# A change to a kernel

A Trainium2 kernel in raw Bass. Each change is traced through the code before it is run; then its result is given, and at the end why.

## The inputs

From the reference program:

~~~python
D_MODEL = 1024
BATCH = 1
SEQ = 128
DEPTH = 1
DEC_BATCH = 1
DEC_SEQ = 512
PAST_LEN = 256
GRID_W = 64
ATT_WIDTH = D_MODEL // 2
CONV_WIDTH = D_MODEL - ATT_WIDTH
HEAD_DIM = 64
N_ATT_HEADS = ATT_WIDTH // HEAD_DIM
CONV_K = 3
WIN_ROWS_MAX = 8
WIN_COLS = 16
COL_BLOCK = 16
KEY_SPAN = COL_BLOCK + WIN_COLS
N_COL_BLOCKS = GRID_W // COL_BLOCK
CTX_Q_BLOCK = 128
N_GROUPS = 4
EXPERTS_PER_GROUP = 4
N_EXPERTS = N_GROUPS * EXPERTS_PER_GROUP
TOP_K = 2
D_EXPERT = D_MODEL // 4
ALPHA = (2 * DEPTH) ** 0.25
BETA = (8 * DEPTH) ** -0.25
LN_EPS = 1e-5
NEG_INF = -1e30
kernel_name = "hybrid_natten_shortconv_hmoe_diffusion_step"
_drawn_inputs = setup_inputs
def setup_inputs(seed: int = 0) -> dict:
    key = jax.random.key(seed)
    ks = jax.random.split(key, 22)
    D = D_MODEL
    mix = ATT_WIDTH + CONV_WIDTH
    def nrm(k, shape, s):
        return s * jax.random.normal(k, shape, jnp.float32)
    return {
        "x_prompt": nrm(ks[0], (BATCH, SEQ, D), 1.0),
        "x_sample": nrm(ks[1], (DEC_BATCH, DEC_SEQ, D), 1.0),
        "cache_k": nrm(ks[2], (DEC_BATCH, DEPTH, N_ATT_HEADS, PAST_LEN, HEAD_DIM), 1.0),
        "cache_v": nrm(ks[3], (DEC_BATCH, DEPTH, N_ATT_HEADS, PAST_LEN, HEAD_DIM), 1.0),
        "c": nrm(ks[4], (DEC_BATCH, D), 1.0),
        "c_ctx": nrm(ks[5], (D,), 1.0),
        "w_ada": nrm(ks[6], (DEPTH, D, 6 * D), 0.5 * D ** -0.5),
        "b_ada": nrm(ks[7], (DEPTH, 6 * D), 0.02),
        "w_in": nrm(ks[8], (DEPTH, D, 3 * ATT_WIDTH + 3 * CONV_WIDTH), D ** -0.5),
        "conv_w": nrm(ks[9], (DEPTH, CONV_K, CONV_WIDTH), CONV_K ** -0.5),
        "rpb": nrm(ks[10], (DEPTH, N_ATT_HEADS, 2 * WIN_ROWS_MAX - 1, 2 * WIN_COLS - 1), 0.1),
        "w_out": nrm(ks[11], (DEPTH, mix, D), BETA * mix ** -0.5),
        "ln1_g": 1.0 + nrm(ks[12], (DEPTH, D), 0.02),
        "ln1_b": nrm(ks[13], (DEPTH, D), 0.02),
        "w_router_group": nrm(ks[14], (DEPTH, D, N_GROUPS), D ** -0.5),
        "b_router_group": nrm(ks[15], (DEPTH, N_GROUPS), 0.01),
        "w_router_expert": nrm(ks[16], (DEPTH, D, N_EXPERTS), D ** -0.5),
        "b_router_expert": nrm(ks[17], (DEPTH, N_EXPERTS), 0.01),
        "w_expert_in": nrm(ks[18], (DEPTH, N_EXPERTS, D, 2 * D_EXPERT), D ** -0.5),
        "w_expert_out": nrm(ks[19], (DEPTH, N_EXPERTS, D_EXPERT, D), BETA * D_EXPERT ** -0.5),
        "ln2_g": 1.0 + nrm(ks[20], (DEPTH, D), 0.02),
        "ln2_b": nrm(ks[21], (DEPTH, D), 0.02),
    }
def setup_inputs(seed=0):
    import zlib
    import numpy as np
    out = dict(_drawn_inputs(seed))
    spreads = {}
    factors = {'cache_k': 8.0,
     'cache_v': 6.845,
     'rpb': 64.0,
     'ln1_g': 2.789,
     'b_router_group': 159.06,
     'b_router_expert': 45.259,
     'ln2_g': 25.804,
     'ln2_b': 23.994,
     'ln1_b': 3.844}
    for name, (base, spread) in spreads.items():
        noise = np.random.default_rng([zlib.crc32(name.encode()), seed]).standard_normal(out[name].shape)
        drawn = base * np.exp(spread * noise) if base else spread * noise
        out[name] = __import__('jax').numpy.asarray(drawn.astype(out[name].dtype))
    for name, factor in factors.items():
        out[name] = (out[name] * factor).astype(out[name].dtype)
    return out
~~~

## The kernel

This version passes the check below. Parts that the changes do not touch are left out, as marked.

~~~python
import concourse.bass as bass
from concourse import mybir
from contextlib import ExitStack
def build(nc, ins, outs):
    fp32 = mybir.dt.float32
    fp32r = mybir.dt.float32r
    i32 = mybir.dt.int32
    ALU = mybir.AluOpType
    ACT = mybir.ActivationFunctionType
    AX = mybir.AxisListType
    NS = ins["x_sample"].shape[1]
    NP = ins["x_prompt"].shape[1]
    D = ins["x_sample"].shape[2]
    TOK = NS + NP
    P = 128
    KD = D // P
    NT = TOK // P
    TS = NS // P
    HEADS, PAST, DH = ins["cache_k"].shape[2:]
    AW = HEADS * DH
    HP = HEADS // 2
    GRID = 64
    ROWS = NS // GRID
    NB, CB, SPAN = 4, 16, 32
# ... lines 25 to 27 left out
    NE = ins["w_expert_in"].shape[1]
    NG = 4
    EG = NE // NG
    DE = ins["w_expert_out"].shape[2]
    CH = 512
# ... lines 33 to 35 left out
    CAP = P
    MORE = (2 * TOK) // CAP
    SLOTS = (NE + MORE) * CAP
# ... lines 39 to 42 left out
    TW = DR * SPAN
    UNITS = 2 * HP * NB
    NU = UNITS + 2
    C_ID, C_TRI, C_MASK = 0, P, 2 * P
    C_RANK = C_MASK + 3 * SPAN
    C_E128 = C_RANK + NG
    C_OVER = C_E128 + NE
# ... lines 50 to 56 stand in the diff
            return ctx.enter_context(nc.sbuf_tensor(name, shape, dt))
        def sem(name):
            return ctx.enter_context(nc.semaphore(name))
        act_hi = sb("act_hi", [P, KD * TOK], fp32r)
        act_lo = sb("act_lo", [P, KD * TOK], fp32r)
        w_hi = sb("w_hi", [P, 2, KD * CH], fp32r)
        w_lo = sb("w_lo", [P, 2, KD * CH], fp32r)
        raw = sb("raw", [P, 2, KD * CH])
        g1 = sb("g1", [P, NT * D])
        uni = sb("uni", [P, 11264])
        cond_r = sb("cond_r", [P, KD, 4], fp32r)
        const = sb("const", [P, C_END])
# ... lines 69 to 76 left out
        over_i = sb("over_i", [P, 1 + MORE], i32)
        over_col = sb("over_col", [P, 1], i32)
        slot_i = sb("slot_i", [P, 2, NT], i32)
        PS = ctx.enter_context(nc.psum_tensor("PS", [P, 8, 512], fp32))
        ones = rows
        ident = const[:, C_ID:C_ID + P]
        back = const[:, C_BACK:C_BACK + P]
        tri = const[:, C_TRI:C_TRI + P]
        mask3 = const[:, C_MASK:C_MASK + 3 * SPAN].rearrange("p (a k) -> p a k", a=3)
        def dram(name, shape, dt=fp32):
            return nc.dram_tensor(name, shape, dt, kind="Internal").ap()
        def dap(t, offset, pattern):
            return bass.AP(tensor=t.tensor, offset=offset, ap=pattern)
        v_dram = dram("v_scratch", (NS, AW))
        rp_dram = dram("rpb_padded", (HEADS * DR, RPW))
# ... lines 92 to 98 stand in the diff
        kT = g1[:, HP * TOK:2 * HP * TOK].rearrange("p (m t) -> p m t", m=HP)
        x1 = x_nat
        h_hi = act_hi[:, :].rearrange("p (k t) -> p k t", k=KD)
        h_lo = act_lo[:, :].rearrange("p (k t) -> p k t", k=KD)
        PADW = TOK + 8
        conv_y = uni[:, 0:4 * PADW].rearrange("p (m t) -> p m t", m=4)
        conv_o = uni[:, 4 * PADW:8 * PADW].rearrange("p (m t) -> p m t", m=4)
# ... lines 106 to 110 left out
        silu_t = uni[:, 9100:9100 + P]
# ... lines 112 to 117 left out
        prob = uni[:, 7760:7760 + 1024].rearrange("p (b n) -> p b n", b=2)
        prob_T = uni[:, 8784:8784 + 1024].rearrange("p (b n) -> p b n", b=2)
        att_o = uni[:, 9808:9808 + 1024].rearrange("p (b n c) -> p b n c", b=2, n=NB)
        gate_a = raw[:, 1, 0:2 * D].rearrange("p (j d) -> p j d", j=2)
        lin_a = raw[:, 1, 2 * D:4 * D].rearrange("p (j d) -> p j d", j=2)
        lin_b = [uni[:, 0:D], uni[:, 2 * D:3 * D]]
        ln1_g = uni[:, 3 * D:4 * D]
        ln1_b = uni[:, 4 * D:5 * D]
# ... lines 126 to 139 stand in the diff
        aT_lo = act_lo[:, 2 * D:2 * D + 4 * P].rearrange("p (b k t) -> p b k t", b=2, k=2)
        wo_hi = act_hi[:, 2560:2560 + 2 * D].rearrange("p (k n) -> p k n", k=2)
        wo_lo = act_lo[:, 2560:2560 + 2 * D].rearrange("p (k n) -> p k n", k=2)
        fin_v = raw[:, 0, :].rearrange("p (a d) -> p a d", a=4)
        fin_y = uni[:, 0:NT * 2 * D].rearrange("p (n a d) -> p n a d", n=NT, a=2)
# ... lines 145 to 159 left out
        NCH = NA + len(IN_N) + len(OUT_N)
# ... lines 161 to 168 left out
        E0 = 2 * NCH
        s_const = sem("const_loaded")
        s_small = sem("small_rows_loaded")
        s_silu = sem("silu_steps")
# ... lines 173 to 186 left out
        s_whi = sem("w_hi_ready")
        s_wlo = sem("w_lo_ready")
# ... lines 189 to 198 left out
        s_rpz = sem("rpb_pad_zeroed")
# ... lines 200 to 230 left out
        s_xn = sem("normed_ready")
        s_h2 = sem("h2_ready")
        s_h2s = [sem("h2_stored_0"), sem("h2_stored_1")]
        s_x1 = sem("x1_ready")
        s_plc = sem("pool_chain")
# ... lines 236 to 239 left out
        s_lg = sem("logits_sum_ready")
        s_one = sem("choices_ready")
# ... lines 242 to 251 stand in the diff
        s_hgt = sem("rows_transposed_for_expert")
        s_ghi = sem("gathered_hi_ready")
# ... lines 254 to 267 left out
        s_over = sem("overflow_table_ready")
# ... lines 269 to 300 left out
        def overflow_chunks(eng):
            eng.wait_ge(s_over, 1)
# ... lines 303 to 307 left out
        def _(sp):
            sp.dma_start(const[:, :], ins["const"]).then_inc(s_const, 16)
            def load_chunk(n):
                if n >= 2:
                    sp.wait_ge(s_wlo, 2 * (n - 1))
                sp.dma_start(raw_slot(n), chunk_src(*stream[n])).then_inc(s_raw[n % 2], 16)
# ... lines 314 to 318 left out
            sp.dma_start(x_nat[:, 0:TS, :], ins["x_sample"][0].rearrange("(t p) d -> p t d", p=P)).then_inc(s_x, 16)
            sp.dma_start(x_nat[:, TS, :], ins["x_prompt"][0]).then_inc(s_x, 16)
            for n in range(4, NCH):
                load_chunk(n)
            sp.wait_ge(s_wlo, 2 * (OUT_N[0] + 1))
            for b in range(2):
                sp.wait_ge(s_vout[b], 16 * (TS // 2))
            for n in range(NB):
                for j in range(2):
                    src = dap(v_dram, (j * 4 * GRID + KEY0[n]) * AW, [[GRID * AW, 4], [AW, SPAN], [1, AW]])
                    sp.dma_start(vblk[:, 2 * n + j, :], src).then_inc(s_vb, 16)
            sp.wait_ge(s_wlo, E0)
            sp.wait_ge(s_clo, 1)
            sp.wait_ge(s_mrd, 16)
# ... lines 333 to 335 left out
            sp.dma_start(ln1_g, dap(ins["ln1_g"], 0, [[0, P], [1, D]])).then_inc(s_vec[1], 16)
            sp.dma_start(ln1_b, dap(ins["ln1_b"], 0, [[0, P], [1, D]])).then_inc(s_vec[1], 16)
            mod_vector(gate_a[:, 0, :], 0, 0)
            mod_vector(lin_a[:, 0, :], 2, 0)
            sp.wait_ge(s_yz, 32)
            sp.wait_ge(s_o, NU)
            sp.wait_ge(s_kps, 1)
            sp.dma_start(x1[:, NT - 1, :], ins["x_prompt"][0]).then_inc(s_xr[1], 16)
            mod_vector(lin_b[0], 1, 0)
            sp.dma_start(x1[:, 0:TS, :], ins["x_sample"][0].rearrange("(t p) d -> p t d", p=P)).then_inc(s_xr[0], 16)
            def expert_in(e, slot):
                sp.wait_ge(s_wlo, e + E0 - 1)
                if isinstance(e, int) and e == 1:
                    sp.wait_ge(s_h2, NT)
# ... lines 350 to 356 stand in the diff
                             we_out[e].rearrange("(k p) n -> p k n", p=P)).then_inc(s_rawo[slot], 16)
            for b in range(2):
# ... lines 359 to 361 left out
            with sp.Fori(1, NE // 2) as i:
# ... lines 363 to 365 left out
            sp.wait_ge(s_wlo, E0 + NE - 1)
# ... lines 367 to 369 left out
            sp.dma_start(fin_v[:, 2, :], dap(ins["ln2_g"], 0, [[0, P], [1, D]])).then_inc(s_fv, 16)
            sp.dma_start(fin_v[:, 3, :], dap(ins["ln2_b"], 0, [[0, P], [1, D]])).then_inc(s_fv, 16)
            for n, t in enumerate(T_ORDER):
                sp.wait_ge(s_fin, n + 1)
                dst = outs["y_prompt"][0] if t == NT - 1 else outs["y_sample"][0][t * P:(t + 1) * P, :]
                sp.dma_start(dst, x1[:, t, :]).then_inc(s_done, 16)
            sp.wait_ge(s_done, 16 * NT)
            sp.wait_ge(s_cache, 32)
        @block.gpsimd
        def _(pool):
            nc.gpsimd.memset(rows[:, :], 0.0).then_inc(s_rpz, 1)
            nc.gpsimd.memset(rp_pad, 0.0).then_inc(s_rpz, 1)
            nc.gpsimd.memset(eps, EPS).then_inc(s_rpz, 1)
            pool.wait_ge(s_rpz, 3)
# ... lines 384 to 395 left out
            pool.wait_ge(s_rp, 32)
            for h in range(HEADS):
# ... lines 398 to 409 stand in the diff
            def load_bias(h):
                if h >= 2:
                    pool.wait_ge(s_nm, NB * (h - 1))
                for a in range(3):
                    src = dap(bias_dram, h * CB * 3 * TW + a * TW,
# ... lines 415 to 421 stand in the diff
            for h in range(HEADS):
                load_bias(h)
                if h == 2:
                    for j in range(2):
                        r0 = (NE + j * MORE // 2) * CAP
                        pool.dma_start(y_dram[r0:r0 + MORE // 2 * CAP, :].rearrange("(p a) d -> p (a d)", p=P),
                                       g1[:, :]).then_inc(s_yz, 16)
            for n, t in enumerate(T_ORDER):
                pool.wait_ge(s_xn, n + 1)
                nc.gpsimd.tensor_tensor(x1[:, t, :], x1[:, t, :], ln1_g, ALU.mult).then_inc(s_plc, 1)
                pool.wait_ge(s_h2, n + 1)
# ... lines 433 to 445 stand in the diff
            def gather(c, b, col):
                pool.indirect_dma_start(hg[:, b, :], None, h2_dram,
                                        bass.IndirectOffsetOnAxis(ap=col, axis=0)).then_inc(s_hg[b], 16)
            def store_rows(c):
                pool.wait_ge(s_ya, c + 1)
                pool.wait_ge(s_yd, c + 1)
                pool.dma_start(y_dram[c * CAP:(c + 1) * CAP, :], y_sb[:, c % 2, :]).then_inc(s_yst[c % 2], 16)
# ... lines 453 to 461 left out
            with pool.If(more > 0):
                with pool.Fori(0, more) as i:
                    pool.wait_ge(s_hgt, i + NE)
                    nc.gpsimd.tensor_copy(over_col[:, :], list_s[:, bass.ds(i + NE, 1)]).then_inc(s_ovc, 1)
                    with pool.If(more > 0):
                        pool.wait_ge(s_ovc, i + 1)
                    pool.indirect_dma_start(hg[:, 1, :], None, h2_dram,
                                            bass.IndirectOffsetOnAxis(ap=over_col[:, 0:1], axis=0)).then_inc(s_ovg, 16)
                    pool.wait_ge(s_ya, i + (NE + 1))
                    pool.wait_ge(s_yd, i + (NE + 1))
                    pool.dma_start(y_dram[bass.ds((i + NE) * CAP, CAP), :], y_sb[:, 1, :]).then_inc(s_ovs, 16)
                    pool.wait_ge(s_ovs, 16 * i + 16)
# ... lines 474 to 480 stand in the diff
                    pool.indirect_dma_start(fin_y[:, n, c, :], None, y_dram,
                                            bass.IndirectOffsetOnAxis(ap=slot_i[:, c, t:t + 1], axis=0)).then_inc(s_fy[n], 16)
            def gate_rows(n):
# ... lines 484 to 487 left out
                nc.gpsimd.tensor_tensor(y1, y1, fin_v[:, cond_of(T_ORDER[n]), :], ALU.mult).then_inc(s_fm, 1)
# ... lines 489 to 496 left out
        def _(act):
            act.wait_ge(s_rpz, 1)
# ... lines 499 to 503 left out
            nc.scalar.activation(silu_t[96:112, :], rows[96:112, :], ACT.Exp, scale=-1.0).then_inc(s_silu, 1)
# ... lines 505 to 507 left out
            def split_hi(n):
# ... lines 509 to 511 left out
                for h in range(2):
                    half = slice(h * 4 * CH, (h + 1) * 4 * CH)
                    nc.scalar.activation(w_hi[:, n % 2, half], raw[:, n % 2, half], ACT.Copy).then_inc(s_whi, 1)
# ... lines 515 to 614 left out
            def mix_hi(g):
                act.wait_ge(s_ot, g + 1)
                src = PS[:, 6 + g % 2, :]
# ... lines 618 to 623 left out
                else:
                    nc.scalar.activation(h_hi[:, 0:HP, NS:TOK], src.rearrange("p (m t) -> p m t", m=HP), ACT.Copy).then_inc(s_mhi, 1)
# ... lines 626 to 633 left out
            def h2_copy(n):
                act.wait_ge(s_h2t, n + 1)
                if n >= 1:
                    act.wait_ge(s_lg, n)
                else:
                    act.wait_ge(s_mlo, HP + 1)
                nc.scalar.activation(h2_T[:, 0:4, :], PS[:, 4, :].rearrange("p (k t) -> p k t", k=4), ACT.Copy)
                nc.scalar.activation(h2_T[:, 4:8, :], PS[:, 5, :].rearrange("p (k t) -> p k t", k=4), ACT.Copy).then_inc(s_h2c, 1)
# ... lines 642 to 644 left out
            def normed(n):
                act.wait_ge(s_nb, n + 1)
                nc.scalar.activation(x1[:, T_ORDER[n], :], ln_t[:, n % 2, :], ACT.Identity, bias=nbias[:, n % 2:n % 2 + 1],
                                     scale=rstd[:, n % 2:n % 2 + 1]).then_inc(s_xn, 1)
            root(0)
            normed(0)
            for n in range(1, NT):
# ... lines 652 to 658 stand in the diff
                    act.wait_ge(s_mo, NT)
                else:
                    act.wait_ge(s_hid, e - 1)
                nc.scalar.activation(w_hi[:, b, :], raw[:, b, :], ACT.Copy).then_inc(s_whi, 1)
# ... lines 663 to 678 left out
                nc.scalar.activation(aT_hi[:, b, :, :], PS[:, 4, 0:2 * P].rearrange("p (k t) -> p k t", k=2), ACT.Copy).then_inc(s_ahi, 1)
            def y_copy(c, b):
                act.wait_ge(s_y, c + 1)
# ... lines 682 to 691 stand in the diff
                for b in range(2):
                    c = 2 * i + b
# ... lines 694 to 708 left out
            with act.If(more > 0):
                act.wait_ge(s_yst[1], 16 * (NE // 2))
                with act.Fori(0, more) as i:
                    e = act.value_load(over_i[0:1, bass.ds(i + 1, 1)], min_val=0, max_val=NE - 1)
                    act.wait_ge(s_wlo, i + (E0 + NE))
# ... lines 714 to 719 left out
                    nc.scalar.activation(w_hi[:, 1, :], raw[:, 1, :], ACT.Copy).then_inc(s_whi, 1)
# ... lines 721 to 731 left out
            act.wait_ge(s_slot, 1)
# ... lines 733 to 739 left out
        def _(dve):
            chain = [0]
            def link(ins_):
                chain[0] += 1
                ins_.then_inc(s_dv, 1)
                dve.wait_ge(s_dv, chain[0])
            V = nc.vector
            dve.wait_ge(s_silu, 1)
            link(V.tensor_scalar(silu_t[96:112, :], silu_t[96:112, :], 1.0, None, ALU.add))
            link(V.reciprocal(silu_t[96:112, :], silu_t[96:112, :]))
            V.tensor_tensor(rows[96:112, :], rows[96:112, :], silu_t[96:112, :], ALU.mult).then_inc(s_silu, 1)
# ... lines 751 to 753 left out
            V.tensor_tensor(cond_r[:, :, 2:4], cols[:, 96:96 + 2 * KD].rearrange("p (j k) -> p k j", j=2),
                            cond_r[:, :, 0:2].bitcast(fp32), ALU.subtract).then_inc(s_cl, 1)
# ... lines 756 to 761 left out
            def mod_columns(bank, first, end):
                src = PS[:, bank, 0:4 * (end - first)].rearrange("p (s j) -> p s j", j=4)
# ... lines 764 to 849 left out
            def scale_out(u):
# ... lines 851 to 860 left out
                else:
# ... lines 862 to 865 left out
                    V.tensor_tensor(att_o[:, 0, :, j * DH:(j + 1) * DH],
                                    PS[:, 4 + u % 2, 0:4 * DH].rearrange("p (j d) -> p j d", j=4),
                                    rinv[:, u % 2, :].unsqueeze(2).to_broadcast([P, 4, DH]), ALU.mult).then_inc(s_os, 1)
            def mix_lo(g):
                dve.wait_ge(s_mhi, g + 1)
                src = PS[:, 6 + g % 2, :]
# ... lines 872 to 878 left out
                else:
                    V.tensor_tensor(h_lo[:, 0:HP, NS:TOK], src.rearrange("p (m t) -> p m t", m=HP),
                                    h_hi[:, 0:HP, NS:TOK].bitcast(fp32), ALU.subtract).then_inc(s_mlo, 1)
# ... lines 882 to 903 left out
            for n, t in enumerate(T_ORDER):
# ... lines 905 to 914 left out
                if n >= 2:
                    dve.wait_ge(s_h2s[n % 2], 16 * (n // 2))
                    dve.wait_ge(s_h2t, n - 1)
                    dve.wait_ge(s_xn, n - 1)
# ... lines 919 to 921 left out
                V.tensor_tensor(row, PS[:, b:b + 2, :].rearrange("p a n -> p (a n)"), gate_a[:, j, :], ALU.mult).then_inc(s_mor, 1)
                dve.wait_ge(s_mor, n + 1)
                link(V.scalar_tensor_tensor(out=row, in0=x1[:, t, :], scalar=ALPHA, in1=row, op0=ALU.mult, op1=ALU.add))
                moments(row, n)
                inverse(n)
# ... lines 927 to 937 stand in the diff
            def tile(at, *dims):
                n = 1
                for d in dims:
                    n *= d
                v = rt[:, at:at + NT * n]
                if len(dims) == 1:
                    return v.rearrange("p (t a) -> p t a", t=NT)
                return v.rearrange("p (t a b) -> p t a b", t=NT, a=dims[0])
            gexp, gmax, oh_g = tile(0, NG), tile(100, 1), tile(120, NG)
            tmp16, e4, oh1, oh2 = tile(200, NG, EG), tile(300, EG), tile(340, EG), tile(380, EG)
# ... lines 948 to 953 stand in the diff
                link(V.tensor_tensor(dst, dst, rank, ALU.mult))
                link(V.tensor_reduce(tmp4[:, :, 0:1], dst, AX.X, ALU.max))
                link(V.tensor_tensor(dst, rank, tmp4[:, :, 0:1].to_broadcast([P, NT, NG]), ALU.is_equal))
            link(V.tensor_reduce(gmax, L[:, :, 0:NG], AX.X, ALU.max))
            first_of(L[:, :, 0:NG], gmax, oh_g)
            link(V.tensor_tensor(gexp, L[:, :, 0:NG], gmax.to_broadcast([P, NT, NG]), ALU.subtract))
            link(V.tensor_tensor(tmp16, L[:, :, NG:NG + NE].rearrange("p t (a b) -> p t a b", a=NG),
                                 oh_g.unsqueeze(3).to_broadcast([P, NT, NG, EG]), ALU.mult))
# ... lines 962 to 967 left out
            V.tensor_tensor(d12, m2, m1, ALU.subtract).then_inc(s_one, 1)
# ... lines 969 to 973 left out
            V.tensor_tensor(OHS, OH1, OH2, ALU.add).then_inc(s_one, 1)
# ... lines 975 to 983 left out
            ov = rt[:, 1120:1120 + NE]
            base = rt[:, 1140:1140 + NE]
            t16 = rt[:, 1160:1160 + NE]
            big = rt[:, 1200:1200 + NT * NE].rearrange("p (t e) -> p t e", t=NT)
# ... lines 988 to 990 left out
            link(V.tensor_scalar(ov, cnt, float(CAP), None, ALU.is_gt))
            for j in range(2, NT):
# ... lines 993 to 1010 stand in the diff
            link(V.tensor_tensor(big, big, base.unsqueeze(1).to_broadcast([P, NT, NE]), ALU.mult))
            link(V.tensor_tensor(pos, pos, big, ALU.add))
            link(V.tensor_tensor(pos, pos, const[:, C_E128:C_E128 + NE].unsqueeze(1).to_broadcast([P, NT, NE]), ALU.add))
# ... lines 1014 to 1025 stand in the diff
                                ALU.subtract).then_inc(s_olo, 1)
            def gathered_lo(c, b):
                dve.wait_ge(s_ghi, c + 1)
                for j in range(2):
                    a = V.tensor_tensor(hgT_lo[:, b, 4 * j:4 * j + 4, :], PS[:, 2 + j, :].rearrange("p (k t) -> p k t", k=4),
                                        hgT_hi[:, b, 4 * j:4 * j + 4, :].bitcast(fp32), ALU.subtract)
                a.then_inc(s_glo, 1)
            def silu_up(c, b):
                dve.wait_ge(s_ex, c + 1)
                V.tensor_scalar(sil[:, 1, :], sil[:, 0, :], 1.0, None, ALU.add).then_inc(s_sl, 1)
# ... lines 1036 to 1038 left out
                V.tensor_tensor(sil[:, 1, :], sil[:, 1, :], PS[:, b, 0:DE], ALU.mult).then_inc(s_sl, 1)
# ... lines 1040 to 1042 left out
                V.tensor_tensor(sil[:, 2, :], sil[:, 1, :], PS[:, b, DE:2 * DE], ALU.mult).then_inc(s_sl, 1)
                dve.wait_ge(s_sl, 4 * c + 4)
            def act_lo_sub(c, b):
                dve.wait_ge(s_ahi, c + 1)
                V.tensor_tensor(aT_lo[:, b, :, :], PS[:, 4, 0:2 * P].rearrange("p (k t) -> p k t", k=2),
                                aT_hi[:, b, :, :].bitcast(fp32), ALU.subtract).then_inc(s_alo, 1)
            def y_copy(c, b):
                dve.wait_ge(s_y, c + 1)
# ... lines 1051 to 1057 stand in the diff
                for b in range(2):
                    c = 2 * i + b
                    silu_up(c, b)
# ... lines 1061 to 1084 left out
            def add_rows(n):
                dve.wait_ge(s_fg, n + 1)
                y1, y2 = fin_y[:, n, 0, :], fin_y[:, n, 1, :]
                V.scalar_tensor_tensor(out=y1, in0=y2, scalar=gates[:, 1, T_ORDER[n]:T_ORDER[n] + 1], in1=y1,
                                       op0=ALU.mult, op1=ALU.add).then_inc(s_fs, 1)
# ... lines 1090 to 1095 left out
            dve.wait_ge(s_x1, NT)
# ... lines 1097 to 1106 left out
        def _(pe):
            T = nc.tensor
# ... lines 1109 to 1113 left out
            pe.wait_ge(s_silu, 2)
            T.transpose(PS[:, 0, 0:P], rows[:, :], ident).then_inc(s_rows, 1)
# ... lines 1116 to 1149 left out
            def project(w, m):
# ... lines 1151 to 1155 left out
                for k in range(KD):
# ... lines 1157 to 1165 left out
                    for h in range(2):
                        out = PS[:, 2 * (i % 2) + h, 0:HALF]
                        sl = slice(h * HALF, (h + 1) * HALF)
                        mm = T.matmul(out, b, h_hi[:, k, sl], start=False, stop=l)
                mm.then_inc(s_acc, 1)
            def project_v(t):
# ... lines 1172 to 1176 left out
                for k in range(KD):
                    if t == 0 and k % 4 == 0:
                        pe.wait_ge(s_wlo, 2 * n + k // 4 + 1)
                    mm = three(PS[:, 2 * (i % 2), :], h_hi[:, k, ts], h_lo[:, k, ts], wh[:, k, :], wl[:, k, :], k == 0, k == KD - 1)
                mm.then_inc(s_acc, 1)
            for w in range(6):
# ... lines 1183 to 1196 left out
                elif w == 4:
                    pe.wait_ge(s_ck, 32)
                    pe.wait_ge(s_ar, NA)
                    for m in range(HP):
                        for j in range(2):
                            mm = T.transpose(PS[:, 4 + m // 2, (2 * (m % 2) + j) * P:(2 * (m % 2) + j + 1) * P],
# ... lines 1203 to 1205 left out
            for m in range(HP):
                mm = T.transpose(PS[:, 6, m * P:(m + 1) * P], kT[:, m, NS:TOK], ident)
            mm.then_inc(s_kp, 1)
            def scores(u):
# ... lines 1210 to 1218 left out
                else:
                    for j in range(4):
                        h = 2 * j + u - UNITS
                        g, r = h // 2, (h % 2) * DH
                        mm = T.matmul(PS[:, u % 2, j * P:(j + 1) * P], qT[r:r + DH, g, NS:TOK], kT[r:r + DH, g, NS:TOK],
                                      start=True, stop=True)
                    mm.then_inc(s_s, 1)
            def turn(u):
# ... lines 1227 to 1229 left out
                for j in range(4):
                    mm = T.transpose(PS[:, 2 + u % 2, j * P:(j + 1) * P], prob[:, u % 2, j * P:(j + 1) * P], ident)
                mm.then_inc(s_pt, 1)
            def values(u):
# ... lines 1234 to 1236 left out
                if u < UNITS:
                    h, n = u // NB, u % NB
                    for j in range(4):
                        v = vblk[:, 2 * n + j, h * DH:(h + 1) * DH] if j < 2 else ctx_v[:, j - 2, h * DH:(h + 1) * DH]
                        mm = T.matmul(PS[:, 4 + u % 2, 0:DH], prob_T[:, u % 2, j * P:(j + 1) * P], v, start=(j == 0), stop=(j == 3))
                    mm.then_inc(s_o, 1)
                else:
                    for j in range(4):
                        h = 2 * j + u - UNITS
                        mm = T.matmul(PS[:, 4 + u % 2, j * DH:(j + 1) * DH], prob_T[:, u % 2, j * P:(j + 1) * P],
                                      stage[:, 0, h * DH:(h + 1) * DH], start=True, stop=True)
                    mm.then_inc(s_o, 1)
            def turn_out(g):
# ... lines 1250 to 1255 left out
                for n in range(NB):
                    mm = T.transpose(PS[:, 6 + g % 2, n * P:(n + 1) * P], att_o[:, g % 2, n, :], back if g < HP else ident)
                mm.then_inc(s_ot, 1)
# ... lines 1259 to 1273 left out
            def mix_out(n):
# ... lines 1275 to 1278 left out
                for c in range(2):
                    wh, wl = w_slot(w_hi, OUT_N[c]), w_slot(w_lo, OUT_N[c])
                    for k in range(KD):
                        mm = three(PS[:, 2 * (n % 2) + c, :], h_hi[:, k, ts], h_lo[:, k, ts], wh[:, k, :], wl[:, k, :],
                                   k == 0, k == KD - 1)
                mm.then_inc(s_mo, 1)
            def router(n):
                t = T_ORDER[n]
                pe.wait_ge(s_h2, n + 1)
                if n >= 1:
                    pe.wait_ge(s_h2c, n)
                for k in range(KD):
                    mm = T.transpose(PS[:, 4 + k // 4, (k % 4) * P:(k % 4 + 1) * P], h2_rows[:, n % 2, k * P:(k + 1) * P], ident)
                mm.then_inc(s_h2t, 1)
                pe.wait_ge(s_h2c, n + 1)
                for k in range(KD):
                    mm = T.matmul(PS[:, 6, t * (NG + NE):(t + 1) * (NG + NE)], h2_T[:, k, :], wr[:, k, :],
                                  start=(k == 0), stop=(k == KD - 1))
                mm.then_inc(s_lg, 1)
            pe.wait_ge(s_mlo, HP + 1)
            pe.wait_ge(s_clo, 1)
            pe.wait_ge(s_wlo, E0)
            pe.wait_ge(s_wrl, 32)
            for n in range(NT + 1):
                if n < NT:
# ... lines 1304 to 1316 stand in the diff
                    pe.wait_ge(s_ovg, 16 * (c - NE) + 16)
                else:
# ... lines 1319 to 1321 left out
                for k in range(KD):
                    mm = T.transpose(PS[:, 2 + k // 4, (k % 4) * P:(k % 4 + 1) * P], hg[:, b, k * P:(k + 1) * P], ident)
                mm.then_inc(s_hgt, 1)
            def up(c, b):
                pe.wait_ge(s_wlo, c + E0 + 1)
# ... lines 1327 to 1330 left out
                for k in range(KD):
                    mm = three(PS[:, b, :], hgT_hi[:, b, k, :], hgT_lo[:, b, k, :], wh[:, k, :], wl[:, k, :], k == 0, k == KD - 1)
                mm.then_inc(s_hid, 1)
            def down(c, b):
# ... lines 1335 to 1339 left out
                for h in range(2):
                    for k in range(2):
                        mm = three(PS[:, 6 + h, :], aT_hi[:, b, k, :], aT_lo[:, b, k, :], wo_hi[:, k, h * CH:(h + 1) * CH],
                                   wo_lo[:, k, h * CH:(h + 1) * CH], k == 0, k == 1)
                mm.then_inc(s_y, 1)
            def turn_act(c, b):
                pe.wait_ge(s_sl, 4 * c + 4)
                if not isinstance(c, int) or c >= 1:
                    pe.wait_ge(s_alo, c)
# ... lines 1349 to 1356 stand in the diff
                    c = 2 * i + b
                    up(c, b)
# ... lines 1359 to 1375 left out
def constants():
    import numpy as np
    P, NE, CAP, NT, MORE, SPAN, CB, NS = 128, 16, 128, 5, 10, 32, 16, 8
    ident = np.eye(P, dtype=np.float32)
    tri = np.triu(np.ones((P, P), np.float32), 1)
    k = np.arange(SPAN)[None, :]
    c = CB - 1 - (np.arange(P) % CB)[:, None]
    masks = []
    for kind in range(3):
        key = k + (32, 8, 0)[kind]
        q = c + (48, 16, 0)[kind]
        lo = np.clip(q - 8, 0, 48)
        masks.append(np.where((key >= lo) & (key < lo + 16), 0.0, -1e30).astype(np.float32))
    row = np.concatenate([
# ... lines 1390 to 1397 stand in the diff
_OUTS = [("y_prompt", (1, 128, 1024)), ("y_sample", (1, 512, 1024)), ("new_k", (1, 1, 8, 128, 64)),
         ("new_v", (1, 1, 8, 128, 64))]
def kernel(**inputs):
# ... lines 1401 to 1412 left out
    for name, shape in _OUTS:
        outs[name] = nc.dram_tensor(f"out_{name}", shape, _mybir.dt.float32, kind="ExternalOutput").ap()
# ... lines 1415 to 1417 left out
~~~

## The check

Each version is built for the chip and then run in the instruction-level simulator with its race detector on. The run must end, and the outputs must be finite and agree with the reference within bounds. A version can fail by a data race, a semaphore race, a deadlock, NaN or inf, wrong values, a read of memory that it has not written, or a refusal by the build. The simulator fills memory that was never written with NaN and refuses most reads of bytes that still belong to an earlier tile.

## Change 1, to the kernel above

~~~diff
--- before.py
+++ after.py
@@ -50,7 +50,9 @@
     C_TOK = C_OVER + NE
     C_IOTA = C_TOK + NT
     C_BACK = C_IOTA + MORE
-    C_END = C_BACK + P
+    C_CH = C_BACK + P
+    C_COL = C_CH + NE + MORE + 1
+    C_END = C_COL + P
     ctx = ExitStack()
     with ctx:
         def sb(name, shape, dt=fp32):
@@ -92,7 +94,6 @@
         bias_dram = dram("bias_windows", (HEADS * CB, 3 * TW))
         mod_dram = dram("mod_rows", (4 * KD * 2, P))
         h2_dram = dram("h2_rows", (TOK, D))
-        list_dram = dram("slot_tokens", (SLOTS, 1))
         y_dram = dram("expert_rows", (SLOTS, D))
         x_nat = g1[:, :].rearrange("p (t d) -> p t d", t=NT)
         qT = g1[:, 0:HP * TOK].rearrange("p (m t) -> p m t", m=HP)
@@ -126,14 +127,16 @@
         h2_rows = uni[:, 5200:5200 + 2 * D].rearrange("p (b d) -> p b d", b=2)
         ln_t = uni[:, 8 * D:10 * D].rearrange("p (b d) -> p b d", b=2)
         h2_T = uni[:, 10 * D:11 * D].rearrange("p (k t) -> p k t", k=KD)
-        rt = uni[:, 0:4096]
+        rt = uni[:, 9700:11264]
+        slot_hot = uni[:, 8192:8192 + 2 * NT * P].rearrange("p (i s) -> p i s", i=2 * NT)
+        chunk_ge = uni[:, 7248:7248 + 2 * NT * (NE + MORE + 1)].rearrange("p (i c) -> p i c", i=2 * NT)
+        chunk_tok = uni[:, 7520:7520 + 2 * NT * (NE + MORE)].rearrange("p (i c) -> p i c", i=2 * NT)
         raw_o = uni[:, 0:2 * 2 * D].rearrange("p (b n) -> p b n", b=2)
         hg = uni[:, 4096:4096 + 2 * D].rearrange("p (b n) -> p b n", b=2)
         y_sb = uni[:, 6144:6144 + 2 * D].rearrange("p (b n) -> p b n", b=2)
         sil = uni[:, 8192:8192 + 3 * DE].rearrange("p (b n) -> p b n", b=3)
-        list_s = uni[:, 9120:9120 + NE + MORE].bitcast(i32)
-        list_r = uni[:, 9400:9400 + CAP]
-        slot_f = uni[:, 9200:9200 + 2 * NT].rearrange("p (c t) -> p c t", c=2)
+        list_s = uni[:, 9480:9480 + NE + MORE].bitcast(i32)
+        slot_f = uni[:, 9510:9510 + 2 * NT].rearrange("p (c t) -> p c t", c=2)
         hgT_hi = act_hi[:, 0:2 * D].rearrange("p (b k t) -> p b k t", b=2, k=KD)
         hgT_lo = act_lo[:, 0:2 * D].rearrange("p (b k t) -> p b k t", b=2, k=KD)
         aT_hi = act_hi[:, 2 * D:2 * D + 4 * P].rearrange("p (b k t) -> p b k t", b=2, k=2)
@@ -242,10 +245,8 @@
         s_pos = sem("positions_ready")
         s_slot = sem("slots_ready")
         s_gexp = sem("group_exp_ready")
-        s_lz = sem("list_zeroed")
-        s_lst = sem("list_scattered")
-        s_ll = sem("list_loaded")
-        s_lt = sem("list_transposed")
+        s_hot = sem("list_one_hots_ready")
+        s_lt = sem("list_sums_ready")
         s_lc = sem("list_ready")
         s_rawo = [sem("raw_out_loaded_0"), sem("raw_out_loaded_1")]
         s_hg = [sem("rows_gathered_0"), sem("rows_gathered_1")]
@@ -350,7 +351,8 @@
                 sp.dma_start(raw_slot(slot), we_in[e].rearrange("(k p) n -> p k n", p=P)).then_inc(s_raw[slot], 16)
             def expert_out(e, slot, first):
                 if first:
-                    sp.wait_ge(s_slot, 1)
+                    sp.wait_ge(s_h2, NT)
+                    sp.wait_ge(s_x1, NT)
                 else:
                     sp.wait_ge(s_olo, e - 1)
                 sp.dma_start(raw_o[:, slot, :].rearrange("p (k n) -> p k n", k=2),
@@ -398,12 +400,8 @@
                 for a in range(3):
                     src = dap(rp_dram, h * DR * RPW + RP0 - CB + 8 * a, [[1, CB], [RPW, DR], [1, SPAN]])
                     pool.dma_start(bias_t[CB * h:CB * h + CB, a, :, :], src).then_inc(s_bt, 16)
-            pool.wait_ge(s_silu, 2)
-            nc.gpsimd.memset(silu_t, 0.0).then_inc(s_rpz, 1)
             pool.wait_ge(s_rows, 1)
             nc.gpsimd.memset(ones[:, :], 1.0).then_inc(s_rpz, 1)
-            pool.wait_ge(s_rpz, 5)
-            pool.dma_start(list_dram.rearrange("(p n) a -> p (n a)", p=P), silu_t[:, 0:SLOTS // P]).then_inc(s_lz, 16)
             pool.wait_ge(s_bm, 1)
             pool.dma_start(bias_dram, bias_t.rearrange("p a r k -> p (a r k)")).then_inc(s_bd, 16)
             pool.wait_ge(s_bd, 16)
@@ -415,7 +413,6 @@
                               [[SPAN, ROWS], [3 * TW, CB], [1, LOC]])
                     pool.dma_start(bias_s[:, h % 2, a, :], src).then_inc(s_bias[h % 2], 16)
             pool.wait_ge(s_acc_d, 8)
-            pool.wait_ge(s_lz, 16)
             for j in range(2):
                 pool.dma_start(ctx_v[:, j, :].rearrange("p (h d) -> p h d", h=HEADS),
                                ins["cache_v"][0, 0][:, j * P:(j + 1) * P, :].rearrange("h t d -> t h d")).then_inc(s_cv, 16)
@@ -433,13 +430,6 @@
                 pool.dma_start(h2_dram[t * P:(t + 1) * P, :], h2_rows[:, n % 2, :]).then_inc(s_h2s[n % 2], 16)
                 pool.wait_ge(s_plc, n + 1)
                 nc.gpsimd.tensor_tensor(x1[:, t, :], x1[:, t, :], ln1_b, ALU.add).then_inc(s_x1, 1)
-            pool.wait_ge(s_slot, 1)
-            for c in range(2):
-                for t in range(NT):
-                    pool.indirect_dma_start(list_dram, bass.IndirectOffsetOnAxis(ap=slot_i[:, c, t:t + 1], axis=0),
-                                            const[:, C_TOK + t:C_TOK + t + 1], None).then_inc(s_lst, 16)
-            pool.wait_ge(s_lst, 16 * 2 * NT)
-            pool.dma_start(list_r[0:NE + MORE, :], list_dram.rearrange("(e p) a -> e (p a)", p=CAP)).then_inc(s_ll, 16)
             pool.wait_ge(s_lc, 1)
             for b in range(2):
                 pool.wait_ge(s_h2s[b], 16 * (NT // 2 + 1 - b))
@@ -474,7 +464,7 @@
             for b in range(2):
                 pool.wait_ge(s_yst[b], 16 * (NE // 2))
             pool.wait_ge(s_olo, NE)
-            pool.wait_ge(s_lc, 1)
+            pool.wait_ge(s_slot, 1)
             def token_rows(n):
                 t = T_ORDER[n]
                 for c in range(2):
@@ -652,7 +642,6 @@
                 h2_copy(n - 1)
                 root(n)
                 normed(n)
-            h2_copy(NT - 1)
             def expert_whi(e, b, first=False):
                 act.wait_ge(s_raw[b], 16 * (NCH // 2 + 1) + 8 * (e - b))
                 if first:
@@ -682,10 +671,11 @@
                 if not isinstance(c, int) or c >= 2:
                     act.wait_ge(s_yst[b], 8 * (c - b))
                 nc.scalar.activation(y_sb[:, b, 0:CH], PS[:, 6, :], ACT.Copy).then_inc(s_ya, 1)
+            expert_whi(0, 0, True)
+            h2_copy(NT - 1)
             act.wait_ge(s_one, 1)
             nc.scalar.activation(rt[:, 0:NG * NT], rt[:, 0:NG * NT], ACT.Exp)
             nc.scalar.activation(rt[:, 900:900 + NT], rt[:, 900:900 + NT], ACT.Exp).then_inc(s_gexp, 1)
-            expert_whi(0, 0, True)
             expert_whi(1, 1, True)
             gathered_hi(0, 0)
             def act_pair(i, last=False):
@@ -927,11 +917,13 @@
                 V.tensor_scalar(nbias[:, n % 2:n % 2 + 1], mv[:, n % 2, 0:1], rstd[:, n % 2:n % 2 + 1], -1.0, ALU.mult,
                                 ALU.mult).then_inc(s_nb, 1)
                 scaled(h2_rows[:, n % 2, :], row, n, lin_a[:, j, :], lin_b[j]).then_inc(s_h2, 1)
+            def expert_wlo(e, b):
+                dve.wait_ge(s_whi, e + E0 + 1)
+                V.tensor_tensor(w_lo[:, b, :], raw[:, b, :], w_hi[:, b, :].bitcast(fp32), ALU.subtract).then_inc(s_wlo, 1)
+            expert_wlo(0, 0)
             L = logits[:, :, :]
             dve.wait_ge(s_lg, NT)
-            for b in range(2):
-                dve.wait_ge(s_h2s[b], 16 * (NT // 2 + 1 - b))
-            dve.wait_ge(s_x1, NT)
+            dve.wait_ge(s_xn, NT)
             dve.wait_ge(s_rb, 32)
             link(V.tensor_tensor(L, PS[:, 6, 0:NT * (NG + NE)].rearrange("p (t n) -> p t n", t=NT),
                                  rb[:, :].unsqueeze(1).to_broadcast([P, NT, NG + NE]), ALU.add))
@@ -948,6 +940,7 @@
             m1, m2, e4b, tmp4 = tile(420, 1), tile(440, 1), tile(460, EG), tile(500, NG)
             d12 = rt[:, 900:900 + NT].rearrange("p (t a) -> p t a", t=NT)
             OH1, OH2, OHS = tile(540, NG, EG), tile(640, NG, EG), tile(740, NG, EG)
+            V.memset(rt[:, 740 + NT * NE:740 + (NT + 1) * NE], 0.0)
             rank = const[:, C_RANK:C_RANK + NG].unsqueeze(1).to_broadcast([P, NT, NG])
             def first_of(src, top, dst):
                 link(V.tensor_tensor(dst, src, top.to_broadcast([P, NT, NG]), ALU.is_equal))
@@ -993,18 +986,14 @@
                 link(V.tensor_scalar(t16, cnt, float(CAP * j), None, ALU.is_gt))
                 link(V.tensor_tensor(ov, ov, t16, ALU.add))
             ends = rt[:, 1180:1180 + NE]
-            link(V.memset(base[:, 0:1], 0.0))
-            for e in range(1, NE):
-                link(V.tensor_tensor(base[:, e:e + 1], base[:, e - 1:e], ov[:, e - 1:e], ALU.add))
-            link(V.tensor_tensor(ends, base, ov, ALU.add))
-            over_f = rt[:, 1300:1301 + MORE]
-            le = rt[:, 1320:1320 + MORE * NE].rearrange("p (i e) -> p i e", i=MORE)
-            link(V.tensor_tensor(le, ends.unsqueeze(1).to_broadcast([P, MORE, NE]),
-                                 const[:, C_IOTA:C_IOTA + MORE].unsqueeze(2).to_broadcast([P, MORE, NE]), ALU.is_le))
-            link(V.tensor_reduce(over_f[:, 1:1 + MORE], le, AX.X, ALU.add))
-            link(V.tensor_scalar(over_f[:, 1:1 + MORE], over_f[:, 1:1 + MORE], float(NE - 1), None, ALU.min))
-            link(V.tensor_copy(over_f[:, 0:1], ends[:, NE - 1:NE]))
-            V.tensor_copy(over_i[:, :], over_f).then_inc(s_over, 1)
+            steps = [ends, rt[:, 30:30 + NE]]
+            src = ov
+            for i in range(4):
+                dst, w = steps[(i + 1) % 2], 1 << i
+                V.tensor_copy(dst[:, 0:w], src[:, 0:w])
+                link(V.tensor_tensor(dst[:, w:NE], src[:, w:NE], src[:, 0:NE - w], ALU.add))
+                src = dst
+            link(V.tensor_tensor(base, ends, ov, ALU.subtract))
             link(V.tensor_scalar(base, base, float(CAP), None, ALU.mult))
             link(V.tensor_tensor(base, base, const[:, C_OVER:C_OVER + NE], ALU.add))
             link(V.tensor_scalar(big, pos, float(CAP), None, ALU.is_ge))
@@ -1014,12 +1003,33 @@
             for c, oh in ((0, OH1), (1, OH2)):
                 link(V.tensor_tensor(big, pos, oh.rearrange("p t a b -> p t (a b)"), ALU.mult))
                 link(V.tensor_reduce(slot_f[:, c, :], big, AX.X, ALU.add))
+            slots = rt[:, 50:50 + 2 * NT]
+            place = rt[:, 70:70 + 2 * NT]
+            slot_v = slot_f.rearrange("p c t -> p (c t)")
+            NC1 = NE + MORE + 1
+            link(V.tensor_tensor(chunk_ge, slot_v.unsqueeze(2).to_broadcast([P, 2 * NT, NC1]),
+                                 const[:, C_CH:C_CH + NC1].unsqueeze(1).to_broadcast([P, 2 * NT, NC1]), ALU.is_ge))
+            link(V.tensor_reduce(slots, chunk_ge, AX.X, ALU.add))
+            link(V.scalar_tensor_tensor(out=place, in0=slots, scalar=-float(CAP), in1=slot_v, op0=ALU.mult, op1=ALU.add))
+            link(V.tensor_tensor(chunk_tok, chunk_ge[:, :, 0:NC1 - 1], chunk_ge[:, :, 1:NC1], ALU.subtract))
+            for c in range(2):
+                a = V.tensor_tensor(chunk_tok[:, c * NT:(c + 1) * NT, :], chunk_tok[:, c * NT:(c + 1) * NT, :],
+                                    const[:, C_TOK:C_TOK + NT].unsqueeze(2).to_broadcast([P, NT, NC1 - 1]), ALU.mult)
+            for c in range(2):
+                V.tensor_tensor(slot_hot[:, c * NT:(c + 1) * NT, :],
+                                const[:, C_COL:C_COL + P].unsqueeze(1).to_broadcast([P, NT, P]),
+                                place[:, c * NT:(c + 1) * NT].unsqueeze(2).to_broadcast([P, NT, P]), ALU.is_equal).then_inc(s_hot, 1)
             V.tensor_copy(slot_i[:, :, :], slot_f).then_inc(s_slot, 1)
+            over_f = rt[:, 1300:1301 + MORE]
+            le = rt[:, 1320:1320 + MORE * NE].rearrange("p (i e) -> p i e", i=MORE)
+            link(V.tensor_tensor(le, ends.unsqueeze(1).to_broadcast([P, MORE, NE]),
+                                 const[:, C_IOTA:C_IOTA + MORE].unsqueeze(2).to_broadcast([P, MORE, NE]), ALU.is_le))
+            link(V.tensor_reduce(over_f[:, 1:1 + MORE], le, AX.X, ALU.add))
+            link(V.tensor_scalar(over_f[:, 1:1 + MORE], over_f[:, 1:1 + MORE], float(NE - 1), None, ALU.min))
+            link(V.tensor_copy(over_f[:, 0:1], ends[:, NE - 1:NE]))
+            V.tensor_copy(over_i[:, :], over_f).then_inc(s_over, 1)
             dve.wait_ge(s_lt, 1)
             V.tensor_copy(list_s, PS[:, 5, 0:NE + MORE]).then_inc(s_lc, 1)
-            def expert_wlo(e, b):
-                dve.wait_ge(s_whi, e + E0 + 1)
-                V.tensor_tensor(w_lo[:, b, :], raw[:, b, :], w_hi[:, b, :].bitcast(fp32), ALU.subtract).then_inc(s_wlo, 1)
             def expert_olo(e, b):
                 dve.wait_ge(s_ohi, e + 1)
                 V.tensor_tensor(wo_lo, raw_o[:, b, :].rearrange("p (k n) -> p k n", k=2), wo_hi.bitcast(fp32),
@@ -1051,7 +1061,6 @@
                 if not isinstance(c, int) or c >= 2:
                     dve.wait_ge(s_yst[b], 8 * (c - b))
                 V.tensor_copy(y_sb[:, b, CH:2 * CH], PS[:, 7, :]).then_inc(s_yd, 1)
-            expert_wlo(0, 0)
             expert_wlo(1, 1)
             gathered_lo(0, 0)
             def dve_pair(i, last=False):
@@ -1304,13 +1313,13 @@
                     mix_out(n)
                 if n >= 1:
                     router(n - 1)
-            oh = rt[:, 740:740 + NT * NE].rearrange("p (t e) -> p t e", t=NT)
+            oh = rt[:, 740:740 + (NT + 1) * NE].rearrange("p (t e) -> p t e", t=NT + 1)
             pe.wait_ge(s_one, 2)
-            for t in range(NT + 1):
-                for s in range(min(t, NT - 1) + 1):
-                    whole = s < t
-                    mm = T.matmul(PS[:, 7, t * NE:(t + 1) * NE], ones[:, :] if whole else tri, oh[:, s, :],
-                                  start=(s == 0), stop=(s == min(t, NT - 1)))
+            pe.wait_ge(s_rpz, 4)
+            T.matmul(PS[:, 7, 0:(NT + 1) * NE], tri, oh, start=True, stop=False)
+            for s in range(NT):
+                mm = T.matmul(PS[:, 7, (s + 1) * NE:(NT + 1) * NE], ones[:, :],
+                              oh[:, s, :].unsqueeze(1).to_broadcast([P, NT - s, NE]), start=False, stop=(s == NT - 1))
             mm.then_inc(s_pos, 1)
             def turn_rows(c, b, over=False):
                 if over:
@@ -1349,8 +1358,11 @@
                 for k in range(2):
                     mm = T.transpose(PS[:, 4, k * P:(k + 1) * P], sil[:, 2, k * P:(k + 1) * P], ident)
                 mm.then_inc(s_at, 1)
-            pe.wait_ge(s_ll, 16)
-            T.transpose(PS[:, 5, 0:NE + MORE], list_r[0:NE + MORE, :], const[0:NE + MORE, C_ID:C_ID + NE + MORE]).then_inc(s_lt, 1)
+            for i in range(2 * NT):
+                if i % NT == 0:
+                    pe.wait_ge(s_hot, i // NT + 1)
+                mm = T.matmul(PS[:, 5, 0:NE + MORE], slot_hot[:, i, :], chunk_tok[:, i, :], start=(i == 0), stop=(i == 2 * NT - 1))
+            mm.then_inc(s_lt, 1)
             turn_rows(0, 0)
             def pe_pair(i, last=False):
                 for b in range(2):
@@ -1390,8 +1402,10 @@
         np.arange(4, 0, -1), np.arange(NE) * CAP, NE * CAP - CAP - np.arange(NE) * CAP]).astype(np.float32)
     tok = np.arange(NT)[None, :] * P + np.arange(P)[:, None]
     iota = np.arange(MORE)
+    chunks = np.concatenate([np.arange(NE + MORE + 1) * CAP, np.arange(CAP) - CAP])
     return np.concatenate([ident, tri, *masks, np.tile(row, (P, 1)), tok.astype(np.float32),
-                           np.tile(iota, (P, 1)).astype(np.float32), ident[::-1]], axis=1).astype(np.float32)
+                           np.tile(iota, (P, 1)).astype(np.float32), ident[::-1],
+                           np.tile(chunks, (P, 1)).astype(np.float32)], axis=1).astype(np.float32)
 _INS = ["x_prompt", "x_sample", "cache_k", "cache_v", "c", "c_ctx", "w_ada", "b_ada", "w_in", "conv_w", "rpb", "w_out",
         "ln1_g", "ln1_b", "w_router_group", "b_router_group", "w_router_expert", "b_router_expert", "w_expert_in",
         "w_expert_out", "ln2_g", "ln2_b"]
~~~

### Trace

1. Hunks in order.
- Constants: C_CH (27 columns), C_COL (128), C_END grows by 155.
- list_dram is gone.
- `rt` moves to uni[9700:11264]. slot_hot is 8192:9472, chunk_ge 7248:7518, chunk_tok 7520:7780, list_s 9480:9506, slot_f 9510:9520.
- s_hot replaces s_lz, s_lst and s_ll.
- SP: the first expert_out waits for s_h2 and s_x1 at NT instead of s_slot.
- Pool: the silu_t memset, the list zeroing, the scatter and the reload go. The final gather waits for s_slot instead of s_lc.
- ACT: expert_whi(0) precedes h2_copy(4).
- DVE: expert_wlo(0) is early; the s_h2s and s_x1 waits become s_xn. New are a memset, a prefix scan, the one-hots and a late overflow table.
- PE: position counts into bank 7 in 6 matmuls, list sums into bank 5 in 10.
- Host constants are extended.

2. Space. act_hi and act_lo take 40960 bytes, w_hi, w_lo and raw 98304, g1 20480, uni 45056: 204800 in all. const was 531 columns (2124 bytes) and becomes 686 (2744). That gives 207544, plus cond_r 128, against about 212992 usable. About 5.3 KB is left for the small tensors, whose lines 69 to 76 are left out. The total cannot be formed, and growth is 620 bytes. No refusal is shown.

3. Constant order. The host gives ident, tri, masks, row, tok, iota, reversed ident, then 27 chunk bounds and 128 values `np.arange(CAP) - CAP`. C_BACK + P = C_CH, then C_COL = C_CH + 27. The order matches.

4. Does the new `rt` overwrite live data? rt 0:540 is the tail of ln_t and rt 540 up is h2_T. ACT reads ln_t in `normed`, and `dve.wait_ge(s_xn, NT)` closes that. ACT writes h2_T and PE reads it; `dve.wait_ge(s_lg, NT)` closes both. The highest printed index is 1320 + 160 = 1480, below 1564. The places of pos and cnt are left out.

5. ACT order. expert_whi(0) waits for s_raw[0] and s_mo = 5. SP issues expert_in(0) after waiting for s_wlo ≥ E0 - 1, already met. PE issues mix_out(4) before router(3) and router(4), and router(3) needs only h2_copy(3), done earlier. Then h2_copy(4) waits for s_h2t = 5. DVE's early wlo(0) waits for s_whi = E0 + 1, which depends on none of its later work. Its write to w_lo slot 0 follows s_mo through ACT. No cycle appears.

6. SP's early raw_o, uni[0:4096]. lin_b ends with DVE's last s_h2 increment, ln1_g with Pool's mult, which precedes s_x1 = 5. Both are waited for. The old wait also implied s_lg; the place of `wr` is in left-out lines, so nothing rests on it.

7. Semaphore s_rpz: memsets give 3, then `ones` is the fourth, as the silu_t memset is gone. `pe.wait_ge(s_rpz, 4)` needs exactly that. No printed wait for 5 remains.

8. Position counts. `tri` with start=True writes blocks 0 to 5, columns 0:96; block 5 reads rt 820:836, zeroed by the memset. That memset precedes the s_one increments on DVE. Then s = 0 adds tile 0 to blocks 1 to 5, s = 2 adds tile 2 to 3 to 5, s = 4 adds to block 5 only. Block t holds tri·oh[t] plus all earlier tiles, block 5 the totals. start=True clears the bits of the bank once and later matmuls add, the rule the Trainium skill's PSUM page gives. The broadcast operand has 5 - s blocks of 16, equal in count to the output.

9. Scan. i=0: ov to rt30, w=1. i=1: rt30 to ends, w=2. i=2: ends to rt30, w=4. i=3: rt30 to ends, w=8. The inclusive sum ends in `ends`, and base = ends - ov is exclusive. Each unlinked tensor_copy precedes a linked operation on the strict FIFO of DVE; gathered_lo relies on the same last-increment form. rt 30:46 does not touch gexp (0:20) or gmax (100).

10. List. For slot 300: bounds 0, 128, 256 count 3, place = 300 - 384 = -84, and C_COL holds -84 at column 44. 300 = 2·128 + 44. The difference of neighbouring chunk_ge is 1 at chunk 2 only. Last slot 3327: count 26, place -1, column 127, chunk 25. Contracting over tokens, out[44, 2] is the token; unused slots give 0, as the zeroed list did. Token values up to 639 are exact, and the copy to int32 converts them. The tenth matmul stops the group and raises s_lt.

11. s_hot reaches 1 after both chunk_tok multiplications and slot_hot half 0, and 2 after half 1. PE waits for 1 at i=0 and 2 at i=5. `place` and the subtraction are linked. Bank 5 was last read by h2_copy(4), which s_lg = 5 follows.

12. Reuse. sil (8192:8960) and y_sb (6144:8192) cover slot_hot, chunk_ge and chunk_tok. They are written after s_hid and s_y, PE increments later than the list matmuls. h2_rows ends at 7248, exactly where chunk_ge begins, so the dropped s_h2s wait is not needed there.

13. Pool's gather into hg slot 0, uni[4096:5120], overlies ln1_b. Pool's last add reads ln1_b and raises s_x1 to 5. Formerly s_slot implied s_x1 through DVE. Now the gather waits for s_lc and s_h2s. s_h2s is raised by a store issued before that add, and the s_lc chain (s_hot, s_lg, s_xn) holds no s_x1. Only Pool's own order stands between the read and the gather's write.

14. How real is that? Both instructions are on Pool, whose queue is strict FIFO. The Trainium skill's GPSIMD page warns that one Q7 core may start instruction N+1 while others finish N, and SWDGE descriptors come from a pair of cores. So the pages do not strictly promise it. In the run, though, the gather follows s_lc, behind the long DVE chain of routing operations and 16 matmuls, while the add needs only the s_plc and s_h2 work. The read comes first in time; what remains is whether a same-queue read before a DMA write is held unordered. Correction to any reading of step 13 as certain: it is a possible race.

15. Slot users. The final gather waits for s_slot, raised by the slot_i copy; ACT's later wait for s_slot stands. s_over comes after its copy, and its readers wait for it. `ends` is not overwritten in between.

16. Weighing. Values, counts and semaphore sums agree. The riskiest new access is the gather into uni[4096:5120] after the ln1_b read; Pool's queue order, and the `pool.wait_ge(s_lc, 1)` far behind it in time, hold it. If the forecast fails, a data race there comes first. A pass is expected, with moderate confidence.

Verdict before the run: it passes the check (chance of passing: 62 in 100).

### Result

The version failed with a data race.

~~~text
RaceCondition: Single-core race (core 0)
WRITE(uni) without proper synchronization with prior op READ(uni) which is Pool instruction #85, but this WRITE is only synchronized with Pool instructions through #83. The current op is SDMA packets on SWDGE queue 0 (qPoolDynamic) engines 0,1,2,3,4,5,6,7,8,9,10,11,12,13,14,15 (#66 on engine 0).
Prior Instruction I-298 :  PL TensorTensor wait:S[pool_chain]>=5 out=[dt.float32@g1_set+3072:[[5120, 128], [1, 1024]]] in=[dt.float32@g1_set+3072:[[5120, 128], [1, 1024]], dt.float32@uni_set+4096:[[11264, 128], [1, 1024]]] op=AluOpType.add  update:S[x1_ready]++1
Current Instruction I-304 :  PL DMACopy out=[dt.float32@uni_set+4096:[[11264, 128], [1, 1024]]] in=[dt.float32@h2_rows_set:[[1024, 640], [1, 1024]], dt.int32@uni_set+9480:[[11264, 128], [1, 1]], R[Pool_last_index_302]] queue=qPoolDynamic mode=Copy oob_is_err=True cce_op=AluOpType.bypass single_packet=False ant_dge_precooked=False  update:S[rows_gathered_0]+=16
~~~

## Why change 1 failed

Another version passed the same check. Against the failing version:

~~~diff
--- before.py
+++ after.py
@@ -431,6 +431,7 @@
                 pool.wait_ge(s_plc, n + 1)
                 nc.gpsimd.tensor_tensor(x1[:, t, :], x1[:, t, :], ln1_b, ALU.add).then_inc(s_x1, 1)
             pool.wait_ge(s_lc, 1)
+            pool.wait_ge(s_x1, NT)
             for b in range(2):
                 pool.wait_ge(s_h2s[b], 16 * (NT // 2 + 1 - b))
             def gather(c, b, col):
~~~

The message names the pair. The last Pool add, `nc.gpsimd.tensor_tensor(x1[:, t, :], x1[:, t, :], ln1_b, ALU.add).then_inc(s_x1, 1)`, reads `ln1_b` = uni[4096:5120]. The first gather writes `hg` slot 0, uni[4096:5120].

Before the gather, Pool waits for `s_lc` and `s_h2s`. Neither implies that the add has finished. The `h2_dram` stores are issued before the add, and the `s_lc` chain runs through DVE and PE on `s_xn`, `s_lg` and `s_hot`.

Earlier, DVE had `dve.wait_ge(s_x1, NT)` before raising `s_slot`, and Pool had `pool.wait_ge(s_slot, 1)`. The change dropped both. The wait it added on SP before `raw_o` does not reach Pool before the gather.

The deciding rule is in the message and, between Q7 cores, on the skill's GPSIMD page: Pool issue order does not complete an earlier Pool instruction, so a wait that covers its completion, or an explicit drain, must stand between. The repair's `pool.wait_ge(s_x1, NT)`, NT = 5, stands before the gathers. It covers all five adds and cures the race.

No page promises that, on a chip, every Q7 core has finished reading before the gather writes. The long routing chain makes a hit improbable, but no page settles it (not run).

The trace in hindsight. Step 13 found the exact pair and correctly listed the waits that miss it. Step 14 went wrong: "Both instructions are on Pool, whose queue is strict FIFO" and "The read comes first in time". It took issue order and a likely time gap for an order, straight after citing the warning that one core may start N+1 while others finish N. Step 16 repeated this: "Pool's queue order, and the `pool.wait_ge(s_lc, 1)` far behind it in time, hold it".

The printed code was enough. The add's only completion signal is `s_x1`. No wait on `s_x1` leads to `s_lc`, and the kernel makes Pool wait on its own `s_plc` between the multiply and the add.

Step 9 holds: each copy is followed by a linked operation that DVE completes later. `gathered_lo`, in the version that passed, uses the same form, but that precedent only supports this reason and does not replace it.

To carry over. When a change drops or moves a wait, list every completion it carried indirectly to other engines. For a Pool gather or DMA that overwrites a buffer an earlier Pool compute instruction read, require a wait chain that covers that instruction's completion, or an explicit drain; queue order or a long delay does not replace it.
